# A change to a kernel

A Trainium2 kernel in raw Bass. Each change is traced through the code before it is run; then its result is given, and at the end why.

## The inputs

From the reference program:

~~~python
D_MODEL = 1024
BATCH = 1
SEQ = 256
DEPTH = 4
DEC_BATCH = 8
DEC_SEQ = 4
PAST_LEN = 2048
PAGE_SIZE = 128
N_MIXERS = 3
LAYER_MIXER = tuple(i % N_MIXERS for i in range(DEPTH))
N_GDN = LAYER_MIXER.count(0)
N_MLA = LAYER_MIXER.count(1)
N_MLSTM = LAYER_MIXER.count(2)
GDN_HEADS = D_MODEL // 128
GDN_DK = 128
GDN_DV = 128
GDN_CONV = 4
GDN_CHUNK = 64
GDN_QKV = GDN_HEADS * (2 * GDN_DK + GDN_DV)
GDN_Z = GDN_HEADS * GDN_DV
MLA_HEADS = D_MODEL // 128
MLA_NOPE = 128
MLA_ROPE = 64
MLA_V = 128
MLA_Q_RANK = 3 * D_MODEL // 8
MLA_KV_RANK = D_MODEL // 4
MLA_SCALE = (MLA_NOPE + MLA_ROPE) ** -0.5
ROPE_THETA = 10000.0
Q_BLOCK = 128
ML_HEADS = 4
ML_DK = D_MODEL // (2 * ML_HEADS)
ML_DV = D_MODEL // ML_HEADS
ML_CHUNK = 64
ML_QK = ML_HEADS * ML_DK
ML_V = ML_HEADS * ML_DV
D_FF = ((8 * D_MODEL // 3 + 127) // 128) * 128
EPS = 1e-6
kernel_name = 'hybrid_gdn_mla_mlstm_macaron_step'
~~~

## The kernel

This version passes the check below. Parts that the changes do not touch are left out, as marked.

~~~python
from contextlib import ExitStack
import numpy as np
import concourse.bass as bass
from concourse import mybir
F32 = mybir.dt.float32
F32R = mybir.dt.float32r
I32 = mybir.dt.int32
ALU = mybir.AluOpType
ACT = mybir.ActivationFunctionType
AX = mybir.AxisListType
P = 128
D = 1024
KC = D // P
SEQ = 256
NB, NT = 8, 4
NS = NB * NT
T = SEQ + NS
# ... lines 18 to 23 left out
CH = 64
HG = 8
MH = 8
LH = 4
# ... lines 28 to 35 left out
UNIT = 2048
NRAW = 4
NSPL = 2
def tables():
    def pack(items):
        cols, at, n = [], {}, 0
# ... lines 42 to 47 left out
        return np.concatenate(cols, axis=1), at
# ... lines 49 to 67 left out
    seqcol = (np.arange(NS)[:, None] // NT == np.arange(NB)[None, :]).astype(np.float32)
    pickcol = np.zeros((P, 23), np.float32)
    pickcol[:, 15] = 1.0
    gdn += [("pickcol", pickcol), ("seq", np.tile(seqcol, (4, 1))), ("keep", rows(~start_g)), ("eye", np.eye(HG, dtype=np.float32)),
            ("pick", np.eye(HG, dtype=np.float32).reshape(HG, 2, 4).transpose(0, 2, 1).reshape(HG, 8))]
# ... lines 73 to 79 stand in the diff
    ang = (inv[:, None] * pos[None, :]).astype(np.float32)
    causal = np.where(i <= j, 0.0, NEG).astype(np.float32)
    own = np.full((NS, NB, NS), NEG, np.float32)
    for b in range(NB):
# ... lines 84 to 91 left out
SIGNALS = {
# ... lines 93 to 109 left out
        a_ev_a=40, a_ev_d=40, a_sp=8, a_spt=8, a_own_p=1, a_ce=1, a_wkt=4, a_cqn=3, a_ckv=1, a_cq_split=3, a_dve_seq=36,
        a_kr=1, a_q_cos=4, a_q=4, a_k=4, a_qz=1, a_qr2=1, a_olt=1, a_olf=2, a_s_hi=1,
        a_tok=1, a_pm=8, a_max=8, a_pn=8, a_o_low=8, a_o_split=1, a_own_m=1, a_own_s=1, a_smax=8,
        a_sol=8, a_cd=1, a_c=1, a_cb=2, a_po=1, a_so=1,
# ... lines 114 to 125 stand in the diff
DOWN_K = (6, 6, 5, 5)
NGAIN = DEPTH * 6 * KC
NCONV = 2 * 4 * (GQKV // P)
V_GAIN, V_CONV, V_GN = 0, NGAIN, NGAIN + NCONV
# ... lines 130 to 171 left out
def trunk(nc, a, subs):
# ... lines 173 to 175 left out
    def sb(name, shape, dt=F32):
# ... lines 177 to 187 left out
    def sem(name):
        name = place[here[0]][name][0] if name in place.get(here[0], {}) else name
        if name not in sems:
            sems[name] = ctx.enter_context(nc.semaphore(name))
        return sems[name]
    def before(name):
        return place[here[0]][name][1] if name in place.get(here[0], {}) else 0
    def once(eng, name, v):
        eng.wait_ge(sem(name), v + before(name))
    with ctx:
# ... lines 198 to 200 left out
        w_hi = [sb(f"w_hi{s}", [P, UNIT], F32R) for s in range(NSPL)]
        w_lo = [sb(f"w_lo{s}", [P, UNIT], F32R) for s in range(NSPL)]
        x = sb("x", [P, KC, T])
        xn_at = nc.sbuf_base
        xn_hi = sb("xn_hi", [P, KC, T], F32R)
        xn_lo = sb("xn_lo", [P, KC, T], F32R)
        base = sb("base", [P, 2 * P + CH])
        ident, swapped, ones = base[:, 0:P], base[:, CH:CH + P], base[:, P + CH:2 * P + CH]
        vec = sb("vec", [P, V_ALL])
        eps_t = sb("eps_t", [P, 4])
        rr = sb("rr", [P, 2, T])
# ... lines 212 to 217 stand in the diff
        mix_words = (nc.sbuf_usable_end - free_at) // 4
        def at(name, shape, word, dt=F32):
            assert word + int(np.prod(shape[1:])) <= mix_words, (name, mix_words)
            return nc.alloc_sbuf_tensor_at(name, shape, dt, offset=free_at + 4 * word)
# ... lines 222 to 227 left out
        hi_ready, lo_ready, unit_used = sem("hi_ready"), sem("lo_ready"), sem("unit_used")
# ... lines 229 to 238 left out
        def slot(u, i=0):
            return (u + sum(e + 2 <= u + (0 if isinstance(i, int) else 4) for e in entries)) % NSPL
# ... lines 241 to 248 left out
        def wview(buf, u):
            _, k, n = units[u]
            return buf[:, 0:k * n].rearrange("p (k n) -> p k n", k=k)
        def xin(t):
            return (y, sq, fbuf)[t][:].rearrange(("p k t -> p (k t)", "p a b t -> p (a b t)")[t == 2])[:, 0:D]
        def spread(buf, u):
            _, k, n = units[u]
# ... lines 256 to 262 left out
        def sp_unit(sp, u):
            if u >= NRAW:
                sp.wait_ge(lo_ready, u - NRAW + 1)
            if u == 0:
                sp.dma_start(wview(raw[0], 0)[:, 0:H], units[0][0][:, 0:H]).then_inc(sem("first_in"), 16)
                sp.dma_start(wview(raw[0], 0)[:, H:KC], units[0][0][:, H:KC]).then_inc(raw_in[0], 16)
                return
            sp.dma_start(wview(raw[u % NRAW], u), units[u][0]).then_inc(raw_in[u % NRAW], 16)
        def act_split(act, u, i=0):
# ... lines 272 to 275 left out
            if last_use > 0:
                act.wait_ge(unit_used, 4 * i + last_use)
# ... lines 278 to 292 left out
        def pe_unit(pe, u, outs, hi, lo, start, stop, i=0, ready=None, late=0, leave=None, first=0, middle=None):
            _, nk, n = units[u]
            pe.wait_ge(lo_ready, 4 * i + u + 1)
            wh, wl = wview(w_hi[slot(u, i)], u), wview(w_lo[slot(u, i)], u)
            for m, out in enumerate(outs):
                if late and m == 1:
                    pe.wait_ge(ln_done, late)
                elif middle is not None and m == 1:
                    middle()
                c = slice(m * P, min((m + 1) * P, n))
                for k in (*range(first, nk), *range(first)):
                    if ready is not None and m == 0:
                        ready(k)
                    st, sp_ = start and k == first, stop and k == (first - 1) % nk
                    pe.matmul(out, wh[:, k, c], hi(k), start=st, stop=False)
                    pe.matmul(out, wh[:, k, c], lo(k), start=False, stop=False)
                    last = pe.matmul(out, wl[:, k, c], hi(k), start=False, stop=sp_)
                if leave is not None and m == 0:
                    last.then_inc(half_used, 1)
                    pe_leave_part(pe, leave)
            last.then_inc(unit_used, 1)
# ... lines 314 to 358 left out
        def pe_filled(pe, u, bank, count, cols=T):
# ... lines 360 to 451 left out
        def pe_lead(pe, n):
# ... lines 453 to 457 left out
            def term(g, m, bank, hi, lo, stop):
                wh, wl = entry_weights(n, g)
# ... lines 460 to 532 left out
        def xn(part):
            return lambda k: part[:, k, :]
        def entry_weights(n, g):
            u = ubase[n] + g
            hi, lo = (second_hi, second_lo) if g else (w_hi[slot(u)], w_lo[slot(u)])
# ... lines 538 to 553 left out
        def pe_enter_unit(pe, n, outs, last_half_low=None):
            weights = [tuple(entry_weights(n, g)) for g in range(2)]
            for k in range(led(n), KC):
# ... lines 557 to 561 left out
                for g, out, c in outs:
                    hi, lo = weights[g]
# ... lines 564 to 600 left out
        def pe_out(pe, n, u0, hi, lo, ready, first=0):
# ... lines 602 to 611 left out
        def sp_ffn(sp, n):
            _, l, f = subs[n]
# ... lines 614 to 626 left out
        def pe_ffn(pe, n):
# ... lines 628 to 634 left out
            def pair(j, i, jj):
# ... lines 636 to 667 left out
        def act_ffn(act, n):
            u0, f0 = ubase[n], nffn[n] * PAIRS
            def pair(j, i, first=False, second=False):
# ... lines 671 to 700 left out
        def dve_ffn(dve, n):
            u0, f0 = ubase[n], nffn[n] * PAIRS
            def pair(j, i, first=False, second=False):
# ... lines 704 to 763 left out
        token_tiles = [(slice(0, P), a["x_prompt"][0, 0:P, :], a["y_prompt"][0, 0:P, :]),
                       (slice(P, 2 * P), a["x_prompt"][0, P:2 * P, :], a["y_prompt"][0, P:2 * P, :]),
                       (slice(SEQ, T), a["x_sample"].rearrange("b t d -> (b t) d"),
                        a["y_sample"].rearrange("b t d -> (b t) d"))]
        table = {k: v for k, (_, v) in TAB.items()}
        w = [0]
        def carve(name, shape):
            t = at(name, shape, w[0])
            w[0] += -(-int(np.prod(shape[1:])) // 8) * 8
            return t
        KDB = sq[0:NS, 4:8, :].rearrange("p k t -> p (k t)")[:, 0:NB * P].rearrange("p (b e) -> p b e", b=NB)
        if any(q[0] == "gdn" for q in subs):
# ... lines 776 to 788 left out
            CE, COLS = carve("g_ce", [P, 4, 18]), rr[:, 1, :]
# ... lines 790 to 845 left out
        smp = lambda v: v[..., SEQ:T]
        tile = lambda p: slice(p * P, (p + 1) * P)
        chunk = lambda p, e: slice(p * P + e * CH, p * P + e * CH + CH)
        LNB, GG, GB, SP_, AB = 0, 1, 2, 4, 6
# ... lines 850 to 852 left out
        DBANK, KQBANK, ZBANK, XBANK, XTBANK = ((2, 3), (4, 5)), (6, 7), (2, 6), (4, 5), (7, 3)
        TBANK, UBANK, WBANK = (1, 1, 1, 1, 1, 1, 4, 5), ((2, 4), (3, 7)), ((5, 6), (0, 2))
        SUBANK, QSBANK, AYBANK, OBANK = (4, 5), (2, 6), (3, 7), (2, 2, 4, 6, 3, 7)
        halves = lambda e: slice(e * CH, (e + 1) * CH)
        quarter = lambda q: slice(q * NS, (q + 1) * NS)
# ... lines 858 to 925 left out
                                   gt("seq")[:, :, None].to_broadcast([P, NB, P]), ALU.mult).then_inc(sem("g_ym"), 1)
# ... lines 927 to 1317 left out
        def act_gdn(act, n):
            gi, u0 = subs[n][2], ubase[n]
            by_token = lambda v: v.rearrange("p k (b t) -> p k b t", b=NB)
            def first_tap(i):
# ... lines 1322 to 1331 left out
                for k in range(2):
                    last = act.activation(cacc[:, slot_, k, 0:CW - 3], cbuf[:, slot_, k, 0:CW - 3], ACT.Copy,
                                          scale=vec[:, r + k:r + k + 1])
# ... lines 1335 to 1364 left out
            def first_high(g):
# ... lines 1366 to 1368 left out
                hi, _ = split_first(n, g)
# ... lines 1370 to 1379 left out
            def v_scaled(t):
                g, p = t // 4, t // 2 % 2
                once(act, "g_t", t + 1)
                for hh in range(4):
                    c = 8 * p + 4 * g + hh
                    last = act.activation(Vb[:, g, p, hh, :], psum[:, TBANK[t], hh * P:(hh + 1) * P], ACT.Copy,
                                          scale=CE[:, 0, c:c + 1])
# ... lines 1387 to 1446 left out
            seq, cnt = sem("g_act_seq"), [1]
# ... lines 1448 to 1471 left out
            def q_scaled(p):
                for g in range(2):
                    once(act, "g_qs", 2 * p + g + 1)
                    for hh in range(4):
                        c = 8 * p + 4 * g + hh
                        rows = slice(0, P) if p else halves(1 - g)
                        last = act.activation(O[rows, g, p, hh, :], psum[rows, QSBANK[g], hh * P:(hh + 1) * P], ACT.Copy,
                                              scale=CE[rows, 3, c:c + 1])
# ... lines 1480 to 1488 left out
            def normed(p, g):
                for hh in range(4):
                    c = 8 * p + 4 * g + hh
                    last = act.activation(O[:, g, p, hh, :], O[:, g, p, hh, :], ACT.Copy, scale=RO[:, c:c + 1])
                last.then_inc(sem("g_on"), 1)
# ... lines 1494 to 1533 left out
        def act_gates(act, part):
            seq = sem("g_act_seq")
# ... lines 1536 to 1559 left out
        def dve_gdn(dve, n):
            gi, u0 = subs[n][2], ubase[n]
            seq, cnt = sem("g_dve_seq"), [0]
# ... lines 1563 to 1601 left out
            dve.tensor_copy(smask_r[:], gt("smask")).then_inc(sem("g_tabr"), 1)
# ... lines 1603 to 1618 left out
            both = y[0:HG, SP_:SP_ + 2, :]
# ... lines 1620 to 1634 left out
                                      gt("eye")[:, None, :].to_broadcast([HG, 12, HG]), ALU.mult).then_inc(sem("g_egx"), 1)
# ... lines 1636 to 1695 left out
            def first_low(g):
                once(dve, "g_x", g + 1)
                hi, lo = split_first(n, g)
# ... lines 1699 to 1764 left out
            def gated(k):
                p, g = (None, None, 0, 0, 1, 1)[k], k % 2
                once(dve, "g_ot", max(k, 1) + 1)
                src = psum[:, OBANK[k], o_cols(k)]
# ... lines 1769 to 1841 left out
        def gates(dve, step):
            once(dve, "g_lnp", 1)
            once(dve, "g_alog", 1)
            both = y[0:HG, SP_:SP_ + 2, :]
# ... lines 1846 to 1853 left out
            dve.tensor_copy(gsm[:, 8:16, None], g4[:, :, NT - 1:NT]).then_inc(sem("g_gl"), 1)
            dve.tensor_tensor(rows8(GB), rows8(GG), rows8(LNB), ALU.add).then_inc(sem("g_rows"), 1)
        def gate_ends(dve):
# ... lines 1857 to 1861 left out
            dve.tensor_tensor(smp(ends).rearrange("h (b t) -> h b t", b=NB),
                              g4[:, :, NT - 1:NT].to_broadcast([HG, NB, NT]), g4, ALU.subtract).then_inc(sem("g_rows"), 1)
# ... lines 1864 to 1872 left out
        if any(q[0] == "mlstm" for q in subs):
            w[0] = 0
            LC = 256
# ... lines 1876 to 1889 stand in the diff
            nall, nout = carve("l_nall", [P, LH + NB * LH]), carve("l_nout", [LH + NB * LH, P])
            DN, RD, RS = carve("l_dn", [P, 2, LH]), carve("l_rd", [P, 2, LH]), carve("l_rs", [P, 3])
            gb, m0, mnew = carve("l_gb", [LH, 2]), carve("l_m0", [LH, NB]), carve("l_mnew", [LH, 1 + NB])
# ... lines 1893 to 1899 stand in the diff
            LFT = [lf[:, 512 * k:512 * k + 512].rearrange("p (h i) -> p h i", h=4) for k in range(4)]
            LFS = [lf[:, 2048 + P * g:2048 + P * g + P].rearrange("p (h i) -> p h i", h=4) for g in range(2)]
        def lt(name):
            o, n_, r = table["c_mlstm"][name]
            return ltab[0:r, o:o + n_]
        rows4 = lambda r: y[0:LH, r, :]
        LM, LWI, LNM, LWJ, LI, LB, LA, LMT = range(8)
# ... lines 1907 to 1917 stand in the diff
                sp_unit(sp, u)
            once(sp, "unit_used", u0)
            sp.dma_start(ltab[:], a["c_mlstm"]).then_inc(sem("l_tab_in"), 16)
# ... lines 1921 to 1932 left out
            for p in range(2):
                once(sp, "l_c_new", 16 * p + 16)
                for h in (2 * p, 2 * p + 1):
                    sp.dma_start(a["ml_C_s"][g, :, h].rearrange("b d e -> d b e"), Cin[h][:, :, 0:LC]
                                 ).then_inc(sem(("l_c0_saved", "l_c_out0")[h > 0]), 16)
# ... lines 1938 to 1940 left out
            for h in range(LH):
                sp.dma_start(a["ml_C_p"][g, 0, h], Cp[:, h, 0:LC]).then_inc(sem("l_c_out1"), 16)
# ... lines 1943 to 1954 left out
        def pool_mlstm(pool, n):
            once(pool, "l_qw", 1)
            pool.memset(QM[:], 0.0).then_inc(sem("l_zero"), 1)
            once(pool, "l_zero", 1)
# ... lines 1959 to 1972 stand in the diff
            once(pe, "l_tab_in", 80)
            pe.transpose(psum[:, 6, 0:NB * LH], nrow[:], ident[0:NB * LH, 0:NB * LH]).then_inc(sem("l_n_turned"), 1)
            for i in range(1, 8):
# ... lines 1976 to 1999 stand in the diff
            for h in (0, 1):
                ml_products(pe, h)
            o_tile(pe, n, 1, ())
# ... lines 2003 to 2027 left out
            pe.wait_ge(lo_ready, u0 + 14)
            wh, wl = wview(w_hi[slot(u0 + 13)], u0 + 13), wview(w_lo[slot(u0 + 13)], u0 + 13)
# ... lines 2030 to 2041 left out
            last.then_inc(unit_used, 1)
            once(pe, "l_nall", 1)
            pe.transpose(psum[0:LH + NB * LH, 7, 0:P], nall[:], ident).then_inc(sem("l_n_turned"), 1)
            pe_out(pe, n, u0 + 13, xn(xn_hi), xn(xn_lo), None, first=1)
# ... lines 2046 to 2071 stand in the diff
            wh, wl = wview(w_hi[slot(u)], u), wview(w_lo[slot(u)], u)
            out, c, pairs = psum[:, t % 2, 0:T], tile(t % 2), list(pairs)
            for k in range(KC):
                pe.matmul(out, wh[:, k, c], xn_hi[:, k, :], start=k == 0, stop=False)
                pe.matmul(out, wh[:, k, c], xn_lo[:, k, :], start=False, stop=False)
                last = pe.matmul(out, wl[:, k, c], xn_hi[:, k, :], start=False, stop=k == KC - 1)
                if k == KC - 1:
                    last.then_inc(unit_used if t % 2 else sem("l_zt"), 1)
                if k in ((1, 4, 7), (2, 6), (1, 5))[max(t - 5, 0)] and pairs:
                    ml_update(pe, pairs.pop(0))
        def ml_samples(pe):
            once(pe, "l_n0", 1)
            once(pe, "l_tabr", 1)
            bank = psum[:, 6, :]
            pe.matmul(bank[:, 0:NS], identL[:], smaskL[:], start=True, stop=False)
            for h in range(LH):
# ... lines 2088 to 2116 stand in the diff
                pe.matmul(psum[quarter(h), 7, 0:LC + 1], WSs[quarter(h), :], lvs[quarter(h), :], start=True, stop=False)
            once(pe, "l_qm", 1)
            for h in range(LH):
                once(pe, f"l_c_in{h}", 16)
            for b in range(NB):
                for h in range(LH):
                    last = pe.matmul(psum[quarter(h), 7, 0:LC + 1], QM[:, h, b, :], Cin[h][:, b, :], start=False,
                                     stop=b == NB - 1)
# ... lines 2125 to 2138 stand in the diff
                once(pe, "l_w", 4)
                once(pe, "l_st", 4)
                once(pe, "l_ones", 1)
            else:
# ... lines 2143 to 2149 left out
            last.then_inc(sem("l_num"), 1)
        def ml_keys_turned(pe, p):
# ... lines 2152 to 2154 left out
            last.then_inc(sem("l_kt"), 1)
        def ml_state(pe, h):
# ... lines 2157 to 2159 left out
            last.then_inc(sem("l_cp"), 1)
        def ml_turned(pe, k):
# ... lines 2162 to 2167 left out
            else:
                once(pe, "l_hs", 1)
                once(pe, "l_f", 1)
                for e in range(2):
                    last = pe.transpose(psum[:, 4, tile(e)], Hs[:, tile(e)], ident)
            last.then_inc(sem("l_ot"), 1)
# ... lines 2174 to 2191 stand in the diff
                    act.wait_ge(seq, before("l_act_seq") + 1)
                    act.activation(tmp4(2), tmp4(1), ACT.Ln, bias=ones[0:LH, 0:1]).then_inc(sem("l_lnp"), 1)
                elif i == 2:
                    act_split(act, u0 + 5)
# ... lines 2196 to 2202 stand in the diff
                else:
                    act.wait_ge(unit_used, u0 + 10 + t // 2)
                act.activation(lo[:, t, :], psum[:, t % 2, 0:T], ACT.Copy).then_inc(sem("l_o"), 1)
            def o_sigmoid(j):
# ... lines 2207 to 2211 left out
                act.activation(v, v, ACT.Sigmoid).then_inc(sem("l_sg"), 1)
            def weights(h):
                once(act, "l_d", h + 1)
                src = psum[:, 2 + h % 2, :]
                act.activation(WST[:, h, 0:SEQ], src[:, 0:SEQ], ACT.Exp, bias=LCOL[:, h:h + 1])
                act.activation(WST[:, h, SEQ:384], src[:, SEQ:384], ACT.Exp, bias=LCOL[:, LH + h:LH + h + 1]
                               ).then_inc(sem("l_w"), 1)
            def normed(it):
                once(act, "l_r", it + 1)
                for h in range(LH):
                    act.activation(Hn[:, it, h, :], psum[:, NBANK[it][h], 0:LC], ACT.Copy, scale=RD[:, it, h:h + 1]
# ... lines 2223 to 2230 stand in the diff
            weights(2)
            weights(3)
            act_split(act, u0 + 11)
            act.preload_act_table_set("sigmoid_and_others")
            o_sigmoid(0)
            once(act, "l_r_s", 1)
            act.activation(Hs[:], psum[:, 7, 0:LC], ACT.Copy, scale=RS[:, 2:3]).then_inc(sem("l_hs"), 1)
# ... lines 2238 to 2246 left out
            for h in range(LH):
                once(act, "l_cp", h + 1)
                act.activation(Cp[:, h, :], psum[:, CBANK[h], 0:LC + 1], ACT.Copy).then_inc(sem("l_cpe"), 1)
            o_sigmoid(2)
            def high(k):
                it, g = l_item(k)
                once(act, "l_f", k + 1)
                src, cols = (LFS[g], slice(SEQ, T)) if it is None else (LFT[2 * it + g], tile(it))
                act.activation(xn_hi[:, 4 * g:4 * g + 4, cols], src, ACT.Copy).then_inc(sem("l_o_hi"), 1)
            act.wait_ge(unit_used, u0 + 13)
# ... lines 2257 to 2262 left out
            for i in range(H):
# ... lines 2264 to 2269 left out
                if i == 0:
                    act.preload_act_table_set("natural_log_exp_and_others")
                    once(act, "l_n_turned", 2)
                    act.activation(nout[:], psum[0:LH + NB * LH, 7, 0:P], ACT.Copy).then_inc(sem("l_n_out"), 1)
# ... lines 2274 to 2276 left out
        def dve_mlstm(dve, n):
            u0 = ubase[n]
            seq, cnt = sem("l_dve_seq"), [0]
            def step(ins):
                cnt[0] += 1
                ins.then_inc(seq, 1)
                dve.wait_ge(seq, before("l_dve_seq") + cnt[0])
            def kq_normed(i):
                dve.wait_ge(unit_used, u0 + i + 2)
                dst = lkq[:, (LH + 2 * i) % (2 * LH):(LH + 2 * i) % (2 * LH) + 2, :]
# ... lines 2287 to 2292 stand in the diff
                else:
                    dve.wait_ge(unit_used, u0 + 13)
                dve.tensor_tensor(lo[:, t, :], psum[:, t % 2, 0:T], rr[:, 0, :], ALU.mult).then_inc(sem("l_o_last"), 1)
            dve_split(dve, u0 + 2)
            dve.memset(lv[:, :, :, LC:LC + 1], 1.0)
            dve.memset(lvs[:, LC:LC + 1], 1.0).then_inc(sem("l_ones"), 1)
# ... lines 2299 to 2305 stand in the diff
            kq_normed(0)
            dve.tensor_tensor(rows4(LI), psum[0:LH, 4, 0:T], rr[0:LH, 0, :], ALU.mult)
            step(dve.tensor_tensor(tmp4(0), psum[32:32 + LH, 4, 0:T], rr[32:32 + LH, 0, :], ALU.mult))
            dve.tensor_scalar(rows4(LI), rows4(LI), gb[:, 0:1], None, ALU.add)
            step(dve.tensor_scalar(tmp4(0), tmp4(0), gb[:, 1:2], None, ALU.add))
            dve.scalar_tensor_tensor(out=tmp4(1), in0=tmp4(0), scalar=-1.0, in1=tmp4(0), op0=ALU.mult,
                                     op1=ALU.max).then_inc(sem("l_abs"), 1)
# ... lines 2313 to 2315 left out
            last.then_inc(sem("l_n0"), 1)
            for i in range(8):
# ... lines 2318 to 2321 left out
                if i == 1:
# ... lines 2323 to 2336 left out
                    dve.tensor_copy(mnew[:, 1:], sq3(rows4(LMT))[:, :, NT - 1]).then_inc(sem("l_m_new"), 1)
                    dve.tensor_tensor(sq3(rows4(LWI)), m0[:, :, None].to_broadcast([LH, NB, NT]), sq3(rows4(LM)), ALU.subtract)
                    dve.tensor_tensor(rows4(LWJ)[:, 0:SEQ], rows4(LA)[:, 0:SEQ],
                                      rows4(LM)[:, SEQ - 1:SEQ].to_broadcast([LH, SEQ]), ALU.subtract)
# ... lines 2341 to 2360 stand in the diff
                                             ).then_inc(sem("l_c_new"), 1)
            def scores(h):
                once(dve, "l_kk", h + 1)
                once(dve, "l_w", h + 1)
                dve.tensor_tensor(WST[:, h, :], psum[:, 4 + h % 2, 0:384], WST[:, h, :], ALU.mult).then_inc(sem("l_st"), 1)
# ... lines 2366 to 2375 left out
            def keys(p):
                once(dve, "l_kt", p + 1)
                dve.tensor_tensor(LKD[:, p], psum[:, 2 + p, :].rearrange("q (h e) -> q h e", h=LH),
# ... lines 2379 to 2389 stand in the diff
            once(dve, "l_ns", 1)
            step(dve.tensor_copy(RS[:, 0:1], psum[:, 7, LC:LC + 1]))
            inverse_of(RS[:, 0:1], LCOL[:, EMCOL + 8:EMCOL + 9], RS[:, 2:3], "l_r_s")
            updated(range(0, 6))
# ... lines 2394 to 2404 left out
            def gated(k):
# ... lines 2406 to 2414 left out
                ins.then_inc(sem("l_f"), 1)
            def low(k):
                it, g = l_item(k)
                once(dve, "l_o_hi", k + 1)
                src, cols = (LFS[g], slice(SEQ, T)) if it is None else (LFT[2 * it + g], tile(it))
                dve.tensor_tensor(xn_lo[:, 4 * g:4 * g + 4, cols], src, xn_hi[:, 4 * g:4 * g + 4, cols].bitcast(F32),
                                  ALU.subtract).then_inc(sem("l_o_split"), 1)
# ... lines 2422 to 2441 left out
            last.then_inc(sem("l_nall"), 1)
# ... lines 2443 to 2497 left out
        LSLOTS, RSLOTS = 4, 3
# ... lines 2499 to 2507 left out
        def sp_mla(sp, n):
# ... lines 2509 to 2518 left out
            for b in range(NB):
# ... lines 2520 to 2525 left out
                for half in range(2):
                    at0 = b * NP + half * 8
                    _, found = nc.values_load_multi_w_load_instructions(
# ... lines 2529 to 2546 left out
        def pool_mla(pool, n):
# ... lines 2548 to 2550 left out
            for b in range(NB):
# ... lines 2552 to 2556 left out
                for half in range(2):
                    at0 = b * NP + half * 8
                    _, found = nc.values_load_multi_w_load_instructions(
# ... lines 2560 to 2565 left out
        def pe_mla(pe, n):
# ... lines 2567 to 2570 left out
            wh, wl = wview(w_hi[slot(u)], u), wview(w_lo[slot(u)], u)
# ... lines 2572 to 2598 left out
            for i in range(4):
# ... lines 2600 to 2606 left out
                wh, wl = wview(w_hi[slot(u)], u), wview(w_lo[slot(u)], u)
# ... lines 2608 to 2717 left out
        def pages_turned(pe, b):
            once(pe, f"a_lat_in{b % LSLOTS}", 16 * NP * (b // LSLOTS + 1))
            for f in range(10):
# ... lines 2721 to 2725 left out
                for j in range(4):
                    if f < 8:
                        src = page_at(b % LSLOTS, f // 2 * 4 + j)[:, f % 2 * P:(f % 2 + 1) * P]
                    else:
                        r = (f - 8) * 8 + 2 * j
                        src = ropes[b % RSLOTS][:, r:r + 2, :].rearrange("p j r -> p (j r)")
# ... lines 2732 to 2813 left out
        def act_mla(act, n):
            u0 = ubase[n]
            seq, cnt = sem("a_act_seq"), [0]
# ... lines 2817 to 2997 left out
            def masked(h):
                once(dve, "a_sc_done", h + 1)
                if h > 0:
                    once(dve, "a_p_turned", h)
                dve.tensor_tensor(pm, psum[:, 5, 0:384], at_("causal"), ALU.add).then_inc(sem("a_pm"), 1)
                once(dve, "a_pm", h + 1)
                dve.tensor_reduce(stat[:, 6:7], pm[:, 0:P], AX.X, ALU.max)
                step(dve.tensor_reduce(stat[:, 7:8], pm[:, P:384], AX.X, ALU.max))
                dve.tensor_scalar(stat[:, 0:2], stat[:, 6:8], -SCALE, None, ALU.mult).then_inc(sem("a_max"), 1)
# ... lines 3007 to 3081 left out
        for src, r0, cnt in ((a["norm_gains"].rearrange("l n (k p) -> (l n k) p", p=P), V_GAIN, NGAIN),
                             (a["gdn_conv_w"].rearrange("g j (k p) -> (g j k) p", p=P), V_CONV, NCONV),
                             (a["gdn_norm_w"], V_GN, 2),
                             (a["mla_q_norm"].rearrange("g (k p) -> (g k) p", p=P), V_QN, QR // P),
                             (a["mla_kv_norm"].rearrange("g (k p) -> (g k) p", p=P), V_KVN, KVR // P)):
# ... lines 3087 to 3284 left out
    for name, shape in OUTS:
# ... lines 3286 to 3289 left out
~~~

## The check

Each version is built for the chip and then run in the instruction-level simulator with its race detector on. The run must end, and the outputs must be finite and agree with the reference within bounds. A version can fail by a data race, a semaphore race, a deadlock, NaN or inf, wrong values, a read of memory that it has not written, or a refusal by the build. The simulator fills memory that was never written with NaN and refuses most reads of bytes that still belong to an earlier tile.

## Change 1, to the kernel above

~~~diff
--- before.py
+++ after.py
@@ -73,7 +73,8 @@
     tri = add(j <= i)
     mls = [("mask", np.concatenate([tri, 0 * tri, tri], axis=1)), ("smask", add(same_seq & (st_k <= st_i))),
            ("keep", rows(~start_m)), ("drop", rows(np.where(start_m, NEG, 0.0))),
-           ("eye", np.eye(LH, dtype=np.float32)), ("seq", np.tile(seqcol, (4, 1)))]
+           ("eye", np.eye(LH, dtype=np.float32)), ("seq", np.tile(seqcol, (4, 1))), ("both", np.eye(P, LH) + np.eye(P, LH, -32)),
+           ("pair", np.tile([[1.0, 0.0]], (P, 1))), ("none", np.zeros((P, 2)))]
     half = ROPE // 2
     inv = (10000.0 ** (-np.arange(half, dtype=np.float32) / half)).astype(np.float32)
     pos = np.where(tok < SEQ, tok, PAST + (tok - SEQ) % NT).astype(np.float32)
@@ -114,12 +115,12 @@
     ),
     "mlstm": dict(
         l_tab_in=80, l_c_in0=16, l_c_in1=16, l_c_in2=16, l_c_in3=16, l_c_out0=48, l_c_out1=64, l_rows_out=64,
-        l_n_turned=2, l_col=1, l_sk=1, l_d=4, l_kk=4, l_ns=1, l_num=2, l_kt=2, l_cp=4, l_u=32, l_ot=5, l_zt=4,
-        l_kq=4, l_v=4, l_o=6, l_o_normed=3, l_o_last=2, l_act_seq=1, l_lnp=1, l_lwi=1, l_colx=1, l_ws=1, l_w=4, l_hs=1, l_hn=8, l_cpe=4, l_sg=4,
-        l_o_hi=6, l_n_out=1, l_c0_saved=16,
-        l_dve_seq=18, l_tabr=1, l_ones=1, l_abs=1, l_m_new=1, l_pre_rows=1, l_n0=1, l_vs=4, l_colc=1, l_qw=1, l_st_s=1,
-        l_kd_s=1, l_st=4, l_kd=2, l_r_s=1, l_r=2, l_c_new=32, l_nall=1, l_f=6, l_o_split=6,
-        l_zero=1, l_qm=1, l_vm=1,
+        l_n_turned=2, l_col=1, l_sk=1, l_sk3=1, l_d=4, l_kk=4, l_ns=1, l_num=2, l_kt=2, l_cp=4, l_u=32, l_ot=5, l_zt=4, l_v_turned=4,
+        l_kq=4, l_v=4, l_v3_hi=4, l_o=6, l_o_normed=3, l_o_last=2, l_act_seq=1, l_lnp=1, l_lwi=1, l_colx=1, l_ws=1, l_w=4, l_hs=1, l_hn=8, l_cpe=4, l_sg=4,
+        l_o_hi=6, l_n_out=1, l_c0_saved=16, l_k3_hi=1,
+        l_dve_seq=18, l_tabr=1, l_ones=1, l_abs=1, l_m_new=1, l_pre_rows=1, l_n0=1, l_vt=4, l_vs=4, l_v3=4, l_colc=1, l_qw=1, l_st_s=1,
+        l_k3f=1, l_k3=1, l_rows_hi=1, l_rows_low=1, l_rows=1, l_zeroed=1, l_st=4, l_kd=2, l_r_s=1, l_r=2, l_c_new=32, l_nall=1, l_f=6, l_o_split=6,
+        l_zero=1, l_qm=1, l_k3m=4,
     ),
 }
 MIXERS = ("gdn", "mla", "mlstm")
@@ -212,6 +213,7 @@
         y = sb("y", [P, KC, T])
         sq_at = nc.sbuf_base
         sq = sb("sq", [P, KC, T])
+        fbuf_at = nc.sbuf_base
         fbuf = sb("fbuf", [P, 2, 2, T])
         psum = ctx.enter_context(nc.psum_tensor("psum", [P, 8, 512], F32))
         free_at = -(-nc.sbuf_base // 64) * 64
@@ -1876,14 +1878,22 @@
             lkq = carve("l_kq", [P, 2 * LH, T])
             lv, lvs = carve("l_v", [P, 2, LH, LC + 1]), carve("l_vs", [P, LC + 1])
             lo = carve("l_o", [P, 2 * LH, T])
+            ltab_at = w[0]
             ltab = carve("l_tab", [P, TAB["c_mlstm"][0].shape[1]])
             Cin = [nc.alloc_sbuf_tensor_at("l_c0", [P, NB, LC + 1], F32, offset=sq_at)]
             Cin += [carve(f"l_c{h}", [P, NB, LC + 1]) for h in range(1, LH)]
+            qm_at = w[0]
             QM, qw = carve("l_qm", [P, LH, NB, NS]), carve("l_qw", [P, LH, NS])
-            Vm = carve("l_vm", [P, NB, LC + 1])
+            K3m = [nc.alloc_sbuf_tensor_at(f"l_k3m{q}", [P, NB, P], F32R, offset=free_at + 4 * at_word)
+                   for q, at_word in enumerate((w[0], w[0] + NB * P, qm_at))]
+            w[0] += 2 * NB * P
             WST, WSs = carve("l_w", [P, LH, 384]), carve("l_ws", [P, NS])
             Hs = carve("l_hs", [P, LC])
-            LKD, LKDs = carve("l_kd", [P, 2, LH, P]), carve("l_kds", [P, P])
+            kd_at = free_at + 4 * w[0]
+            LKD = carve("l_kd", [P, 2, LH, P])
+            both_rows = nc.alloc_sbuf_tensor_at("l_bothr", [32 + LH, 384], F32R, offset=kd_at)
+            K3f = nc.alloc_sbuf_tensor_at("l_k3f", [P, LH, P], F32, offset=kd_at + 4 * 384)
+            K3 = nc.alloc_sbuf_tensor_at("l_k3", [P, LH, P], F32R, offset=fbuf_at)
             Cp = carve("l_cp", [P, LH, LC + 1])
             LCOL = carve("l_col", [P, 158])
             nrow = carve("l_nrow", [NB * LH, P])
@@ -1893,7 +1903,12 @@
             identL = nc.alloc_sbuf_tensor_at("l_identr", [P, P], F32R, offset=free_at + 4 * w[0])
             maskL = nc.alloc_sbuf_tensor_at("l_maskr", [P, 384], F32R, offset=free_at + 4 * (w[0] + P))
             smaskL = nc.alloc_sbuf_tensor_at("l_smaskr", [P, NS], F32R, offset=free_at + 4 * (w[0] + P + 384))
-            w[0] += P + 384 + NS
+            bothL = nc.alloc_sbuf_tensor_at("l_bothsel", [P, LH], F32R, offset=free_at + 4 * (w[0] + P + 384 + NS))
+            w[0] += P + 384 + NS + 8
+            LC2 = LC + 2
+            V3 = [nc.alloc_sbuf_tensor_at(f"l_v3{h}", [P, LC2], F32R, offset=free_at + 4 * (w[0] if h == 3 else ltab_at + (LC2 + 6) * h))
+                  for h in range(LH)]
+            w[0] += LC2 + 6
             assert w[0] <= mix_words, (w[0], mix_words)
             Hn = y[:].rearrange("p k t -> p (k t)")[:, 0:2048].rearrange("p (i h e) -> p i h e", i=2, h=LH)
             lf = lkq[:].rearrange("p k t -> p (k t)")
@@ -1907,11 +1922,14 @@
         LNT = LI
         tmp4 = lambda r: fbuf[0:LH, r // 2, r % 2, :]
         sq3 = lambda v: smp(v).rearrange("p (b t) -> p b t", b=NB)
-        ACOL, WJCOL, EMCOL = 0, 9, 18
-        WB = lambda: LCOL[:, 27:155].rearrange("p (h t) -> p h t", h=LH)
+        ACOL, WJCOL, EMCOL, W3COL, WBCOL = 0, 9, 17, 26, 30
+        WB = lambda: LCOL[:, WBCOL:WBCOL + LH * NS].rearrange("p (h t) -> p h t", h=LH)
+        terms = lambda v: v[:, None, :].to_broadcast([v.shape[0], 4, NS])
+        term = lambda q: slice(NS * q, NS * q + NS)
         NBANK, CBANK, LOBANK = ((2, 3, 4, 5), (4, 5, 2, 3)), (4, 5, 2, 3), (4, 2, 6, 5, 3, 6)
         l_item = lambda k: ((0, 1, None)[k % 3], k // 3)
-        updated_state = lambda q: (2 * (q // (2 * NB)) + q % 2, q // 2 % NB)
+        updated_state = lambda q: (q // NB, q % NB)
+        k3_place = lambda h: K3m[h % 3]
         def sp_mlstm(sp, n):
             g, u0 = subs[n][2], ubase[n]
             for u in range(u0, u0 + NRAW):
@@ -1959,14 +1977,24 @@
             for b in range(NB):
                 last = pool.tensor_copy(QM[:, :, b, NT * b:NT * b + NT], qw[:, :, NT * b:NT * b + NT])
             last.then_inc(sem("l_qm"), 1)
-            once(pool, "l_vs", 4)
             pool.wait_ge(r_ready, 2 * n + 1)
-            pool.tensor_tensor(Vm[:], lvs[:, None, :].to_broadcast([P, NB, LC + 1]),
-                               lt("seq")[:, :, None].to_broadcast([P, NB, LC + 1]), ALU.mult).then_inc(sem("l_vm"), 1)
-            for j in range(3):
+            def masked(h):
+                pool.tensor_tensor(k3_place(h)[0:96], K3[0:96, h, None, :].bitcast(F32).to_broadcast([96, NB, P]),
+                                   lt("seq")[0:96, :, None].to_broadcast([96, NB, P]), ALU.mult).then_inc(sem("l_k3m"), 1)
+            def normed(j):
                 once(pool, "l_o", 2 * j + 2)
                 v = lo[:, 2 * j:2 * j + 2, :]
                 pool.tensor_tensor(v, v, rr[:, 0:1, :].to_broadcast([P, 2, T]), ALU.mult).then_inc(sem("l_o_normed"), 1)
+            once(pool, "l_k3", 1)
+            masked(0)
+            masked(1)
+            normed(0)
+            once(pool, "l_ns", 1)
+            masked(2)
+            normed(1)
+            once(pool, "l_u", NB)
+            masked(3)
+            normed(2)
         def pe_mlstm(pe, n):
             u0 = ubase[n]
             pe_enter(pe, n, [(0, psum[:, m, 0:T], tile(m)) for m in range(2)] + [(1, psum[0:32 + LH, 4, 0:T], slice(0, 32 + LH))])
@@ -1976,24 +2004,15 @@
                 if 2 <= i < 6:
                     once(pe, "l_kq", i - 1)
                 elif i >= 6:
-                    once(pe, "l_v", i - 5)
-                    once(pe, "l_vs", i - 5)
-                u, b = u0 + 1 + i, 2 * (i % 2)
-                if i < 4:
-                    pe_unit(pe, u, [psum[:, b, 0:T], psum[:, b + 1, 0:T]], xn(xn_hi), xn(xn_lo), True, True)
-                else:
-                    pe.wait_ge(lo_ready, u + 1)
-                    wh, wl = wview(w_hi[slot(u)], u), wview(w_lo[slot(u)], u)
-                    for t, (cols, _, _) in enumerate(token_tiles):
-                        out = psum[0:cols.stop - cols.start, b + t // 2, (t % 2) * LC:(t % 2 + 1) * LC]
-                        for k in range(KC):
-                            pe.matmul(out, xn_hi[:, k, cols], wh[:, k, :], start=k == 0, stop=False)
-                            pe.matmul(out, xn_hi[:, k, cols], wl[:, k, :], start=False, stop=False)
-                            last = pe.matmul(out, xn_lo[:, k, cols], wh[:, k, :], start=False, stop=k == KC - 1)
-                    last.then_inc(unit_used, 1)
+                    once(pe, "l_vt", i - 5)
+                b = 2 * (i % 2)
+                pe_unit(pe, u0 + 1 + i, [psum[:, b, 0:T], psum[:, b + 1, 0:T]], xn(xn_hi), xn(xn_lo), True, True)
                 if i == 3:
                     ml_columns(pe, n)
+                elif i >= 5:
+                    ml_values_turned(pe, i - 5)
             o_tile(pe, n, 0, ())
+            ml_values_turned(pe, LH - 1)
             ml_samples(pe)
             for h in (0, 1):
                 ml_decays(pe, h)
@@ -2046,26 +2065,33 @@
         def ml_columns(pe, n):
             once(pe, "l_pre_rows", 1)
             pe.wait_ge(r_ready, 2 * n + 1)
-            for p in range(2):
-                pe.matmul(psum[:, 7, 155 + p:156 + p], rr[0:1, 0, tile(p)], ones[0:1, 0:1], start=True, stop=True)
-            for h in range(LH):
-                pe.matmul(psum[quarter(h), 7, 157:158], smp(rr[0:1, 0, :]), ones[0:1, 0:1], start=True, stop=True)
-            for r, row in enumerate((LA, LWJ, LNT)):
-                c = 9 * r
+            for row, c in ((LA, ACOL), (LWJ, WJCOL), (LNT, EMCOL)):
                 for p in range(2):
                     pe.transpose(psum[:, 7, c + 4 * p:c + 4 * p + 4], rows4(row)[:, tile(p)], ident[0:LH, 0:LH])
-                for h in range(LH):
+                for h in range(LH if c != WJCOL else 0):
                     pe.matmul(psum[quarter(h), 7, c + 8:c + 9], smp(rows4(row)), lt("eye")[:, h:h + 1], start=True, stop=True)
+            pe.matmul(psum[:, 7, W3COL:W3COL + LH], terms(smp(rows4(LWJ))), lt("eye"), start=True, stop=True)
             once(pe, "l_lwi", 1)
             for h in range(LH):
-                last = pe.matmul(psum[:, 7, 27 + NS * h:27 + NS * h + NS], lt("eye")[:, h:h + 1].to_broadcast([LH, P]),
+                last = pe.matmul(psum[:, 7, WBCOL + NS * h:WBCOL + NS * h + NS], lt("eye")[:, h:h + 1].to_broadcast([LH, P]),
                                  smp(rows4(LWI)), start=True, stop=True)
             last.then_inc(sem("l_col"), 1)
+        def ml_values_turned(pe, h):
+            once(pe, "l_vt", h + 1)
+            if h > 0:
+                once(pe, "l_v", h)
+                once(pe, "l_vs", h)
+                once(pe, "l_v3", h)
+            for e in range(2):
+                src = lo[:, 2 * h + e, :]
+                for t in range(2):
+                    pe.transpose(psum[:, 4, t * LC + e * P:t * LC + e * P + P], src[:, tile(t)], ident)
+                last = pe.transpose(psum[:, 5, e * P:(e + 1) * P], terms(smp(src)), ident)
+            last.then_inc(sem("l_v_turned"), 1)
         def o_tile(pe, n, t, pairs):
             u = ubase[n] + 9 + t // 2
             if t < 2:
-                once(pe, "l_v", 3)
-                once(pe, "l_vs", 3)
+                once(pe, "l_vt", 3)
             else:
                 once(pe, "l_o", t - 1)
             pe.wait_ge(lo_ready, u + 1)
@@ -2088,29 +2114,34 @@
                 pe.matmul(bank[quarter(h), 0:NS], lt("eye")[:, h:h + 1].to_broadcast([LH, NS]), smp(rows4(LNM)),
                           start=False, stop=True)
             for h in range(LH):
-                pe.matmul(bank[quarter(h), NS:2 * NS], smp(lkq[:, h, :]), smp(lkq[:, LH + h, :]), start=True, stop=True)
+                last = pe.matmul(bank[quarter(h), NS:2 * NS], smp(lkq[:, h, :]), smp(lkq[:, LH + h, :]), start=True, stop=True)
+            last.then_inc(sem("l_sk"), 1)
+            once(pe, "l_colc", 1)
             for h in range(LH):
-                last = pe.matmul(bank[quarter(h), 2 * NS:2 * NS + P], smp(lkq[:, h, :]), ident, start=True, stop=True)
-            last.then_inc(sem("l_sk"), 1)
+                last = pe.transpose(psum[:, 7, tile(h)], terms(smp(lkq[:, h, :])), ident)
+            last.then_inc(sem("l_sk3"), 1)
         def ml_decays(pe, h):
             if h < 2:
-                once(pe, "l_v", 4)
-                once(pe, "l_vs", 4)
+                once(pe, "l_vt", 4)
+                once(pe, "l_rows", 1)
             else:
                 once(pe, "l_w", h - 1)
             bank = psum[:, 2 + h % 2, :]
-            one = lt("eye")[:, h:h + 1].to_broadcast([LH, P])
             pe.matmul(bank[:, 0:384], identL[:], maskL[:], start=True, stop=False)
-            pe.matmul(bank[:, 0:SEQ], one, rows4(LNM)[:, 0:SEQ], start=False, stop=False)
-            pe.matmul(bank[:, SEQ:384], one, rows4(LNM)[:, P:SEQ], start=False, stop=True).then_inc(sem("l_d"), 1)
+            pe.matmul(bank[:, 0:384], bothL[0:32 + LH, h:h + 1].to_broadcast([32 + LH, P]), both_rows[:], start=False, stop=True
+                      ).then_inc(sem("l_d"), 1)
         def ml_products(pe, h):
             if h >= 2:
                 once(pe, "l_st", h - 1)
+            else:
+                once(pe, "l_v", 4)
+                once(pe, "l_vs", 4)
+                once(pe, "l_v3", 4)
             bank = psum[:, 4 + h % 2, :]
             pe.matmul(bank[:, 0:SEQ], lkq[:, h, 0:P], lkq[:, LH + h, 0:SEQ], start=True, stop=True)
             pe.matmul(bank[:, SEQ:384], lkq[:, h, P:SEQ], lkq[:, LH + h, P:SEQ], start=True, stop=True).then_inc(sem("l_kk"), 1)
         def ml_sample_num(pe):
-            once(pe, "l_colc", 1)
+            once(pe, "l_k3f", 1)
             once(pe, "l_st_s", 1)
             once(pe, "l_ones", 1)
             for h in range(LH):
@@ -2125,14 +2156,15 @@
             last.then_inc(sem("l_ns"), 1)
         def ml_update(pe, j):
             if j == 0:
-                once(pe, "l_kd_s", 1)
-                once(pe, "l_vm", 1)
+                once(pe, "l_st_s", 1)
                 once(pe, "l_hs", 1)
-            else:
-                once(pe, "l_c_new", 2 * j)
             for q in (2 * j, 2 * j + 1):
                 h, b = updated_state(q)
-                pe.matmul(psum[:, 6 + q % 2, 0:LC + 1], LKDs[quarter(h), :], Vm[quarter(h), b, :], start=True, stop=True
+                if b == 0:
+                    once(pe, "l_k3m", h + 1)
+                if q >= 2:
+                    once(pe, "l_c_new", q - 1)
+                pe.matmul(psum[:, 6 + q % 2, 0:LC2], k3_place(h)[0:96, b, :], V3[h][0:96, :], start=True, stop=True
                           ).then_inc(sem("l_u"), 1)
         def ml_num(pe, it):
             if it == 0:
@@ -2174,18 +2206,19 @@
         def act_mlstm(act, n):
             u0 = ubase[n]
             seq = sem("l_act_seq")
+            def values(h):
+                once(act, "l_v_turned", h + 1)
+                act.activation(lv[:, :, h, 0:LC], psum[:, 4, :].rearrange("p (t e) -> p t e", t=2), ACT.Copy).then_inc(sem("l_v"), 1)
+                act.activation(V3[h][0:96, 0:LC], psum[0:96, 5, 0:LC], ACT.Copy)
+                act.activation(V3[h][0:64, LC:LC2], lt("pair")[0:64], ACT.Copy)
+                act.activation(V3[h][64:96, LC:LC2], lt("none")[64:96], ACT.Copy).then_inc(sem("l_v3_hi"), 1)
             act_split(act, u0 + 3)
             act_root(act, 2 * n)
             for i in range(1, 8):
                 if i not in (1, 3):
                     act_split(act, u0 + i + 2)
-                if i >= 4:
-                    act.wait_ge(unit_used, u0 + i + 2)
-                    once(act, "l_colc", 1)
-                    for t in range(2):
-                        last = act.activation(lv[:, t, i - 4, 0:LC], psum[:, 2 * (i % 2), t * LC:t * LC + LC], ACT.Copy,
-                                              scale=LCOL[:, 155 + t:156 + t])
-                    last.then_inc(sem("l_v"), 1)
+                if i >= 5:
+                    values(i - 5)
                 if i == 1:
                     once(act, "l_abs", 1)
                     act.activation(tmp4(1), tmp4(1), ACT.Exp, scale=-1.0).then_inc(seq, 1)
@@ -2196,7 +2229,8 @@
                     once(act, "l_pre_rows", 1)
                     act.activation(smp(rows4(LWI)), smp(rows4(LWI)), ACT.Exp).then_inc(sem("l_lwi"), 1)
                 elif i == 5:
-                    act.activation(LCOL[:, WJCOL:27], LCOL[:, WJCOL:27], ACT.Exp).then_inc(sem("l_colx"), 1)
+                    once(act, "l_colc", 1)
+                    act.activation(LCOL[:, WJCOL:WBCOL], LCOL[:, WJCOL:WBCOL], ACT.Exp).then_inc(sem("l_colx"), 1)
             def o_copy(t):
                 if t % 2 == 0:
                     once(act, "l_zt", t // 2 + 1)
@@ -2223,8 +2257,11 @@
                                    ).then_inc(sem("l_hn"), 1)
             act_split(act, u0 + 10)
             o_copy(0)
+            values(LH - 1)
             once(act, "l_sk", 1)
             act.activation(WSs[:], psum[:, 6, 0:NS], ACT.Exp, bias=LCOL[:, 8:9]).then_inc(sem("l_ws"), 1)
+            once(act, "l_k3f", 1)
+            act.activation(K3[0:96], K3f[0:96], ACT.Copy).then_inc(sem("l_k3_hi"), 1)
             weights(0)
             weights(1)
             o_copy(1)
@@ -2287,6 +2324,12 @@
                 dve.scalar_tensor_tensor(out=dst, in0=psum[:, 2 * (i % 2):2 * (i % 2) + 2, 0:T], scalar=P ** -0.5 if i < 2 else 1.0,
                                          in1=rr[:, 0:1, :].to_broadcast([P, 2, T]), op0=ALU.mult, op1=ALU.mult
                                          ).then_inc(sem("l_kq"), 1)
+            def values_small(h):
+                once(dve, "l_v_turned", h + 1)
+                dve.tensor_copy(lvs[quarter(h), 0:LC], psum[0:NS, 5, 0:LC]).then_inc(sem("l_vs"), 1)
+                once(dve, "l_v3_hi", h + 1)
+                dve.tensor_tensor(V3[h][64:96, 0:LC], psum[64:96, 5, 0:LC], V3[h][64:96, 0:LC].bitcast(F32), ALU.subtract
+                                  ).then_inc(sem("l_v3"), 1)
             def o_last(t):
                 if t == 6:
                     once(dve, "l_zt", 4)
@@ -2299,7 +2342,9 @@
             once(dve, "l_tab_in", 80)
             dve.tensor_copy(identL[:], ident)
             dve.tensor_copy(maskL[:], lt("mask"))
-            dve.tensor_copy(smaskL[:], lt("smask")).then_inc(sem("l_tabr"), 1)
+            dve.tensor_copy(smaskL[:], lt("smask"))
+            dve.tensor_copy(bothL[:], lt("both")).then_inc(sem("l_tabr"), 1)
+            dve.memset(both_rows[:].bitcast(F32), 0.0).then_inc(sem("l_zeroed"), 1)
             dve_split(dve, u0 + 3)
             dve.wait_ge(unit_used, u0 + 2)
             dve.wait_ge(r_ready, 2 * n + 1)
@@ -2341,20 +2386,30 @@
                     dve.tensor_tensor(sq3(rows4(LWJ)), sq3(rows4(LA)),
                                       sq3(rows4(LM))[:, :, NT - 1:NT].to_broadcast([LH, NB, NT]), ALU.subtract
                                       ).then_inc(sem("l_pre_rows"), 1)
+                    once(dve, "l_zeroed", 1)
+                    dve.tensor_copy(both_rows[0:LH, 0:SEQ], rows4(LNM)[:, 0:SEQ]).then_inc(sem("l_rows_hi"), 1)
+                    once(dve, "l_rows_hi", 1)
+                    dve.tensor_tensor(both_rows[32:32 + LH, 0:SEQ], rows4(LNM)[:, 0:SEQ], both_rows[0:LH, 0:SEQ].bitcast(F32),
+                                      ALU.subtract).then_inc(sem("l_rows_low"), 1)
+                    once(dve, "l_rows_low", 1)
+                    dve.tensor_copy(both_rows[:, SEQ:384], both_rows[:, P:SEQ].bitcast(F32)).then_inc(sem("l_rows"), 1)
                 elif i == 4:
                     once(dve, "l_col", 1)
-                    dve.tensor_copy(LCOL[:], psum[:, 7, 0:158]).then_inc(sem("l_colc"), 1)
+                    dve.tensor_copy(LCOL[:], psum[:, 7, 0:WBCOL + LH * NS]).then_inc(sem("l_colc"), 1)
                     once(dve, "l_colc", 1)
                     once(dve, "l_kq", 2)
                     dve.tensor_tensor(qw[:], smp(lkq[:, LH:2 * LH, :]), WB(), ALU.mult).then_inc(sem("l_qw"), 1)
                 if i >= 4:
+                    h = i - 4
                     dve.wait_ge(unit_used, u0 + i + 2)
-                    dve.tensor_scalar(lvs[quarter(i - 4), 0:LC], psum[0:NS, 2 * (i % 2) + 1, 0:LC], LCOL[0:NS, 157:158], None,
-                                      ALU.mult).then_inc(sem("l_vs"), 1)
+                    dve.tensor_tensor(lo[:, 2 * h:2 * h + 2, :], psum[:, 2 * (i % 2):2 * (i % 2) + 2, 0:T],
+                                      rr[:, 0:1, :].to_broadcast([P, 2, T]), ALU.mult).then_inc(sem("l_vt"), 1)
+                if i >= 5:
+                    values_small(i - 5)
             def updated(qs):
                 for q in qs:
                     h, b = updated_state(q)
-                    c = 27 + NS * h + NT * b + NT - 1
+                    c = WBCOL + NS * h + NT * b + NT - 1
                     once(dve, "l_u", q + 1)
                     dve.scalar_tensor_tensor(out=Cin[h][:, b, :], in0=Cin[h][:, b, :], scalar=LCOL[:, c:c + 1],
                                              in1=psum[:, 6 + q % 2, 0:LC + 1], op0=ALU.mult, op1=ALU.add
@@ -2379,11 +2434,15 @@
                                   LCOL[:, WJCOL + LH * p:WJCOL + LH * p + LH, None].to_broadcast([P, LH, P]), ALU.mult
                                   ).then_inc(sem("l_kd"), 1)
             dve_split(dve, u0 + 10)
+            values_small(LH - 1)
+            once(dve, "l_colx", 1)
+            once(dve, "l_sk3", 1)
+            dve.tensor_tensor(K3f[0:96], psum[0:96, 7, :].rearrange("p (h e) -> p h e", h=LH),
+                              LCOL[0:96, W3COL:W3COL + LH, None].to_broadcast([96, LH, P]), ALU.mult).then_inc(sem("l_k3f"), 1)
             once(dve, "l_ws", 1)
-            once(dve, "l_colx", 1)
             dve.tensor_tensor(WSs[:], psum[:, 6, NS:2 * NS], WSs[:], ALU.mult).then_inc(sem("l_st_s"), 1)
-            dve.tensor_scalar(LKDs[:], psum[:, 6, 2 * NS:2 * NS + P], LCOL[:, WJCOL + 8:WJCOL + 9], None, ALU.mult
-                              ).then_inc(sem("l_kd_s"), 1)
+            once(dve, "l_k3_hi", 1)
+            dve.tensor_tensor(K3[NS:2 * NS], K3f[NS:2 * NS], K3[NS:2 * NS].bitcast(F32), ALU.subtract).then_inc(sem("l_k3"), 1)
             for h in range(LH):
                 scores(h)
             dve_split(dve, u0 + 11)
~~~

### Trace

1. Hunks.
 - Tables: `both`, `pair`, `none` join `c_mlstm` (8 columns).
 - Semaphores: `l_sk3, l_v_turned, l_v3_hi, l_k3_hi, l_vt, l_v3, l_k3f, l_k3, l_rows_hi, l_rows_low, l_rows, l_zeroed, l_k3m` are added; `l_kd_s` and `l_vm` go.
 - Layout: `K3m` (two slots plus the QM bytes), `both_rows` and `K3f` in LKD's bytes, `K3` in fbuf, `V3[0..2]` in ltab, `V3[3]` and `bothL` at the end.
 - Columns: EMCOL 17, W3COL 26, WBCOL 30. Updates become head-major.
 - Pool: builds masked K3 instead of Vm.
 - PE: V comes out feature-major, is turned through banks 4 and 5; keys are turned into bank 7; decays and updates use F32R.
 - ACT and DVE: `values`, `values_small`, both_rows, K3f, K3, with changed waits.

2. LCOL columns: A uses 0-7 and 8. WJ uses 9-16, without its ninth column. EM uses 17-24 and 25. W3 is 26-29, WB 30-157. `psum[:, 7, 0:158]` is fully written before the copy. The Exp covers 9:30, so W3 is exponentiated; `EMCOL + 8` is 25. `terms(smp(rows4(LWJ)))` has shape [4,4,32], giving 128 output rows against `eye` [4,4]. The numbering is consistent.

3. Does V3 destroy live table data? The stride is 264 words; V3[2] ends at 528 + 258 = 786. From the printed order, mask takes 0-383 and smask 384-415. Keep and drop, if T wide, take 416-991, leaving `eye`, `seq`, `both`, `pair`, `none` above. Mask and smask are copied before `l_tabr`. ACT writes V3[0] after `l_v_turned` 1, which follows `l_vt` 1, issued by DVE after its i=1 row work. The printed later reads take `eye`, `seq`, `pair` and `none`. The lines that pack the table, and convert the float64 of `np.eye(P, LH)`, are left out.

4. Space: Vm (2056) and LKDs (128) leave. K3m adds 2048, bothL 8, V3[3] 264, and the table 8. Net growth is 144 words, 576 bytes. The total cannot be formed.
 both_rows plus K3f is 384 + 512 = 896 of LKD's 1024 words. K3m[2] is 8*128 = 1024 words, exactly QM's 4*8*32. K3 takes 512 of fbuf's 1152.

5. Does the V path close? PE i=4 writes banks 0,1. DVE waits `unit_used, u0 + 6`, writes lo[:,0:2], signals `l_vt` 1. PE i=5 finishes its unit, then turns head 0 into banks 4,5. DVE i=5 writes lo[:,2:4] and then reads head 0's bank 5. PE i=6 reuses banks 0,1 only after `l_vt` 1, and turns head 1 only after `l_v`, `l_vs`, `l_v3` reach 1. PE i=7 needs `l_vt` 2 and turns head 2 with counts 2.
 o_tile(0) takes bank 0 after `l_vt` 3. Head 3 is turned after counts of 3. Decays take banks 2,3 after `l_vt` 4. Products take 4,5 after `l_v`, `l_vs`, `l_v3` reach 4. These waits cover all readers.

6. Is there a circular wait there? Splits of u0+7, u0+8 and u0+9 need units u0+5, u0+6, u0+7 used, and PE emits each unit before its turn. ACT runs `act_split(u0 + 10)`, o_copy(0), then `values(LH - 1)`, while PE runs o_tile(0), then the turn of head 3. Nothing PE does before o_tile(0) waits for head 3's values. The chain advances.

7. lo is reused for o. o_copy(0) overwrites lo[:,0] after ACT has passed `l_v_turned` 3. Head 3's lo[:,6:8] is replaced by the last o tiles, after `l_zt` 4, long after its transposes. MATMULs complete in program order per the Trainium skill's TensorE page, so `l_zt` covers earlier PE reads.

8. ACT and DVE both read bank 5 after `l_v_turned`: `psum[0:96, 5, 0:LC]` and `psum[0:NS, 5, 0:LC]`. Nothing orders those two. The skill's PSUM page says reads against reads on one bank and quadrant collide on hardware. ACT first reads all of bank 4 (512 columns); DVE could finish its 256 columns meanwhile, but that is timing, not ordering. For head 0 DVE may come later, after `l_vt` 2. Both accesses are reads, so no value depends on their order; whether the detector counts read with read is not shown. This stays open as a risk.

9. V3 contents: `values` writes high parts to rows 0-95 and the pair to 0-63, none to 64-95. DVE then waits `l_v3_hi` and subtracts in rows 64-95. K3 holds high, low, high in rows 0-31, 32-63, 64-95. The product is hi·hi + lo·hi + hi·lo. Column 256 gives k high + k low + 0, which the n update needs. Values agree.

10. Keys: PE waits `l_colc` before overwriting bank 7, signals `l_sk3`. DVE waits `l_colx` and `l_sk3`, writes K3f. ACT waits `l_k3f` after signalling `l_ws`. DVE then takes `l_ws` and `l_k3_hi`. No loop, because K3f precedes DVE's `l_ws` wait. `ml_sample_num` waits `l_k3f` before reusing bank 7.

11. K3m reuse: masked(2) overwrites QM after `l_ns`, incremented on the last sample product. masked(3) overwrites K3m[0] after `l_u` 8, q=0..7 being head 0. Pairs per o tile from t=2 are 3,3,3,3,1,1 = 14, and pairs 14 and 15 follow the o tiles. Pair 12, head 3, falls in t=6; masked(3) needs normed(1), hence `l_o` 4, which o_tile(5) already required. No deadlock.

12. Update banks: q=0 follows `l_st_s` (bank 6) and q=1 `l_hs` (bank 7). q=2 needs `l_c_new` 1, q=16 needs 15, q=31 needs 30, each the prior reader of that bank. Head-major order also serves the store's `16 * p + 16`. The 258 columns fit one bank.

13. both_rows: memset, `l_zeroed`, high, `l_rows_hi`, low, `l_rows_low`, column copy, `l_rows`. Rows 4-31 are zero, so no NaN enters the K=36 product. `both` selects h and 32+h. The subtraction's SBUF inputs start in quadrant 0, with a legal output start of 32. Is `rows4(LNM)` settled before DVE copies it? Its writer and any step are in left-out lines. Rows 4-31 of columns 0-255 are written only through a F32 bitcast; the skill does not say whether the build objects to that for a F32R operand. LKD overwrites these bytes after `l_kt`; that order on PE is in unprinted lines.

14. Removed waits: `l_kd_s` protected bank 6's key block, now gone; `l_vm` is replaced by `l_k3m`. ACT's `l_colc` moved before the Exp, ahead of the bias read `LCOL[:, 8:9]`. Declared counts match increments: `l_v_turned`, `l_vt`, `l_v3_hi`, `l_v3`, `l_k3m` are 4, the other new ones 1.

15. Weighing: no certain fault follows from the printed lines. The riskiest new access is K3m[0]'s reuse, closed by `once(pool, "l_u", NB)`. The residual risks are the paired reads of bank 5, first met, then the unseen LNM ordering and operand checks. The forecast is that the version most likely passes.

Verdict before the run: it passes the check (chance of passing: 70 in 100).

### Result

The version was refused by the build.

~~~text
AssertionError: matmul: the stationary operand (lhsT) lowers to [[2304, 4], [0, 4], [1, 32]], which must be a [K, M] pattern with exactly one free dimension (got 3 dims including the partition dim); slice or rearrange lhsT so its free dims merge (the compiler back end: "RHS AP can only have one free dimension")
  line 3235, in trunk: @block.tensor
  line 3240, in _: PE[sub[0]](pe, n)
  line 2011, in pe_mlstm: ml_columns(pe, n)
  line 2073, in ml_columns: pe.matmul(psum[:, 7, W3COL:W3COL + LH], terms(smp(rows4(LWJ))), lt("eye"), start=True, stop=True)
~~~

## Trying a fix

The message rejects the stationary operand of the `W3COL` matmul. `terms` inserts a zero-step dimension of 4 before the 32 sample columns, so `terms(smp(rows4(LWJ)))` lowers to [[2304, 4], [0, 4], [1, 32]]: four partitions and two free dimensions. A step of 0 with count 4 cannot merge with [1, 32]. Step 2 counted 4 * 32 = 128 output rows but missed this rule. The change set it off by feeding `terms` to PE. The same slip likely stands in its two other uses, `terms(smp(src))` and `terms(smp(lkq[:, h, :]))`, because a transpose is `in.T @ identity` with the data in the stationary place. A repair can repeat the rows on the output side: one matmul per `quarter(q)` from the plain 32 columns. Four quarters are needed for the LCOL copy, three for the readers of rows 0 to 95. The old key block used this form against `ident`.

~~~diff
--- before.py
+++ after.py
@@ -1925,5 +1925,4 @@
         ACOL, WJCOL, EMCOL, W3COL, WBCOL = 0, 9, 17, 26, 30
         WB = lambda: LCOL[:, WBCOL:WBCOL + LH * NS].rearrange("p (h t) -> p h t", h=LH)
-        terms = lambda v: v[:, None, :].to_broadcast([v.shape[0], 4, NS])
         term = lambda q: slice(NS * q, NS * q + NS)
         NBANK, CBANK, LOBANK = ((2, 3, 4, 5), (4, 5, 2, 3)), (4, 5, 2, 3), (4, 2, 6, 5, 3, 6)
@@ -2071,5 +2070,6 @@
                 for h in range(LH if c != WJCOL else 0):
                     pe.matmul(psum[quarter(h), 7, c + 8:c + 9], smp(rows4(row)), lt("eye")[:, h:h + 1], start=True, stop=True)
-            pe.matmul(psum[:, 7, W3COL:W3COL + LH], terms(smp(rows4(LWJ))), lt("eye"), start=True, stop=True)
+            for q in range(4):
+                pe.matmul(psum[quarter(q), 7, W3COL:W3COL + LH], smp(rows4(LWJ)), lt("eye"), start=True, stop=True)
             once(pe, "l_lwi", 1)
             for h in range(LH):
@@ -2087,5 +2087,6 @@
                 for t in range(2):
                     pe.transpose(psum[:, 4, t * LC + e * P:t * LC + e * P + P], src[:, tile(t)], ident)
-                last = pe.transpose(psum[:, 5, e * P:(e + 1) * P], terms(smp(src)), ident)
+                for q in range(3):
+                    last = pe.matmul(psum[quarter(q), 5, e * P:(e + 1) * P], smp(src), ident, start=True, stop=True)
             last.then_inc(sem("l_v_turned"), 1)
         def o_tile(pe, n, t, pairs):
@@ -2119,5 +2120,6 @@
             once(pe, "l_colc", 1)
             for h in range(LH):
-                last = pe.transpose(psum[:, 7, tile(h)], terms(smp(lkq[:, h, :])), ident)
+                for q in range(3):
+                    last = pe.matmul(psum[quarter(q), 7, tile(h)], smp(lkq[:, h, :]), ident, start=True, stop=True)
             last.then_inc(sem("l_sk3"), 1)
         def ml_decays(pe, h):
~~~

Each patched stationary operand has one free dimension of 32, and its output is one quarter, as in the matmuls of the kernel before the change. `last` is still the final access, so every semaphore count holds, and no space is added. Rows 96 to 127 of the turned blocks stay unwritten, but their readers stop at row 96. The remaining risk is a fault hidden behind this refusal: an operand check on `both_rows`, the paired reads of bank 5, or an order in unprinted lines. Chance of passing: 66 in 100.

The patched version failed with a data race.

~~~text
PsumBankConflict: PSUM bank conflict (core 0): Activation READ(psum) and the earlier DVE READ(psum) both use PSUM bank 5, partitions 0-31, and nothing orders them: the earlier instruction is DVE instruction #1187 and engine Activation is only synchronized with DVE instructions through #1184. Two engines may not access one 2048-byte PSUM bank within the same 32-partition quadrant at the same time, reads included and whether or not their bytes overlap (here partitions 0-31 on DVE and 0-95 on Activation): the bank is one single-ported RAM per partition and the hardware does not arbitrate. On trn2 the NEFF runs to completion and NRT reports TRAINIUM_NC_ERROR_TYPE_PSUM_COLLISION (NRT_EXEC_COMPLETED_WITH_ERR, code 1004), a colliding read can return corrupted data and a colliding Activation or DVE write is mostly dropped; measured for every pairing of a PE write, an Activation read or write and a DVE read or write in one block, clean across quadrants and across banks. Order the two with a semaphore wait, or put them on different banks. (neuron-cc's scheduler fences such pairs, in a pass con
~~~

### A second try, on top of the first

The first fault is gone: the build accepts every stationary operand, and the run now reaches the paired reads that step 8 left open. The DVE READ on partitions 0-31 matches `psum[0:NS, 5, 0:LC]` in `values_small`; the Activation READ on 0-95 matches `psum[0:96, 5, 0:LC]` in `values`. Both follow only `l_v_turned`, and Activation knows DVE through #1184, short of #1187. The message is cut after "in a pass con". A repair can order the two engines for each head. DVE already waits for `l_v3_hi` before its second read of bank 5, and that count rises after ACT's reads. Moving this wait ahead of the `lvs` copy orders both DVE reads. PE holds the next turn for `l_vs` and `l_v3`, so the next ACT read follows too. No other printed pair of the change reads one bank unordered.

~~~diff
--- before.py
+++ after.py
@@ -2329,6 +2329,6 @@
             def values_small(h):
                 once(dve, "l_v_turned", h + 1)
+                once(dve, "l_v3_hi", h + 1)
                 dve.tensor_copy(lvs[quarter(h), 0:LC], psum[0:NS, 5, 0:LC]).then_inc(sem("l_vs"), 1)
-                once(dve, "l_v3_hi", h + 1)
                 dve.tensor_tensor(V3[h][64:96, 0:LC], psum[64:96, 5, 0:LC], V3[h][64:96, 0:LC].bitcast(F32), ALU.subtract
                                   ).then_inc(sem("l_v3"), 1)
~~~

The wait now stands before both DVE reads of bank 5. It adds no dependency cycle, because DVE met the same wait one instruction later and ACT never waits for `l_vs` before raising `l_v3_hi`. Counts and space stay as they were. What remains is a fault further on that this stop hid, above all the reuse of `fbuf` and LKD bytes, whose neighbours are partly unprinted, or wrong values. That risk is moderate. Chance of passing: 77 in 100.

The patched version passed the check.

The run confirms that both faults are gone for the check (it was not run on a chip). The second patch cures the bank 5 fault, giving up the overlap of DVE's `lvs` copy with ACT's copies of that head. "ACT never waits for `l_vs`" holds directly; for heads 1 to 3, `l_v_turned` follows the previous head's `l_vs`. Whether the two transposes with `terms` needed replacing was not tested alone.

## Why change 1 failed

The deciding rule comes from the build's message: lhsT has exactly one free dimension. Before the change, the broadcasts printed as stationary operands, such as `lt("eye")[:, h:h + 1].to_broadcast([LH, P])`, had one.

The second rule is in the Trainium skill's PSUM page: two engines may not access one bank and quadrant together, reads included. Before the change, ACT read bank `2 * (i % 2)` for `lv` and DVE the next bank for `lvs`.

On a chip. The build refuses this version, so no program exists and nothing reaches a chip.

The trace in hindsight. Step 2 went wrong. It noted that `terms(smp(rows4(LWJ)))` "has shape [4,4,32], giving 128 output rows" and closed with "The numbering is consistent". It took a shape with the right product for a legal lhsT and never wrote out the step and count pairs.

Steps 5 and 10 followed the other two uses of `terms` only through waits and banks. Step 15 listed operand checks among the residual risks, though no step had tested these operands, and ranked them behind the reads of bank 5.

Step 8 found the second fault and quoted the rule that decides it, then left it open on the ground that "no value depends on their order". That ground is false: the message says that a colliding read can return corrupted data. The rule concerns access to the bank, so the missing order was enough to fail the first patched version. Step 5's "These waits cover all readers" is right for PE's rewrites of the banks; it says nothing of two readers against each other. Step 15 still held that "no certain fault follows from the printed lines".

To carry over. When a change feeds a broadcast or rearranged view to a matmul or transpose as the stationary operand, write its step and count pairs and check that the free dimensions merge into one; a repeat (step 0) outside a unit-step run does not. When two engines access one PSUM bank and quadrant, reads included, find the wait that orders them, and count its absence as a fault.
